# A change to a kernel

A Trainium2 kernel in Tile. Each change is traced through the code before it is run; then its result is given, and at the end why.

## The inputs

From the reference program:

~~~python
D_MODEL = 1024
BATCH = 1
SEQ = 512
DEPTH = 1
GRID_W = 64
CTX_LEN = 256
D_MIX = D_MODEL
RET_HEADS = 4
RET_WIDTH = D_MIX // 2
RET_DK = RET_WIDTH // RET_HEADS
RET_DV = RET_WIDTH // RET_HEADS
GLA_HEADS = 4
GLA_WIDTH = D_MIX - RET_WIDTH
GLA_DV = GLA_WIDTH // GLA_HEADS
GLA_DK = GLA_DV // 2
GLA_RANK = 16
GLA_GATE_NORM = 16.0
CHUNK = 64
ROPE_BASE = 10000.0
N_KEYS = 128
N_EXPERTS = N_KEYS * N_KEYS
PEER_HEADS = 8
PEER_TOPK = 16
PEER_DQ = 256
PEER_BLOCK = 128
N_MOD = 6
EPS = 1e-6
IN_SIZES = (RET_WIDTH, RET_WIDTH, RET_WIDTH, RET_WIDTH,
            GLA_HEADS * GLA_DK, GLA_HEADS * GLA_DK, GLA_WIDTH, GLA_WIDTH,
            GLA_RANK, GLA_RANK)
IN_COLS = sum(IN_SIZES)
F32 = jnp.float32
PLE_DIM = 256
D_MIX_2 = D_MODEL
CONV_WIDTH = D_MIX_2 // 2
CONV_HEADS = 8
POOL_WIDTH = D_MIX_2 - CONV_WIDTH
POOL_WINDOWS = (2, 4, 8, 16)
POOL_GROUP = POOL_WIDTH // len(POOL_WINDOWS)
IN_PROJ_WIDTH = 3 * CONV_WIDTH + POOL_WIDTH
CONV_K = 3
PEER_QDIM = 256
def setup_inputs(seed=0):
    out = dict(first_inputs(seed))
    for name, value in second_inputs(seed + 1).items():
        if name != "x":
            out[name + "_2"] = value
    return out
def setup_inputs(seed=0):
    import zlib
    import numpy as np
    out = dict(_drawn_inputs(seed))
    spreads = {}
    factors = {'norm1_w': 2.829,
     'gla_gk_bias_f': 3.721,
     'gla_gk_bias_b': 3.542,
     'g_ple_2': 7.811,
     'norm2_w': 2.708}
    for name, (base, spread) in spreads.items():
        noise = np.random.default_rng([zlib.crc32(name.encode()), seed]).standard_normal(out[name].shape)
        drawn = base * np.exp(spread * noise) if base else spread * noise
        out[name] = __import__('jax').numpy.asarray(drawn.astype(out[name].dtype))
    for name, factor in factors.items():
        out[name] = (out[name] * factor).astype(out[name].dtype)
    return out
~~~

## The kernel

This version passes the check below. Parts that the changes do not touch are left out, as marked.

~~~python
import math
from contextlib import ExitStack
import numpy as np
import concourse.bass as bass
import concourse.tile as tile
from concourse import mybir
from concourse._compat import with_exitstack
F32 = mybir.dt.float32
F32R = mybir.dt.float32r
I32 = mybir.dt.int32
U32 = mybir.dt.uint32
U8 = mybir.dt.uint8
F16 = mybir.dt.float16
BF = mybir.dt.bfloat16
AF = mybir.ActivationFunctionType
OP = mybir.AluOpType
AX = mybir.AxisListType
P = 128
T = 512
D = 1024
NT = 4
KK = 8
EPS = 1e-6
NEG = -3.0e38
COLS = {}
_o = 0
for _n, _w in (("norm1", 8), ("norm2", 8), ("bmod", 48), ("gmix", 8), ("gffn", 8), ("gple", 8),
               ("pscale", 4), ("conv", 12), ("decay", 8)):
    COLS[_n] = (_o, _o + _w)
    _o += _w
NCOLS = _o
NC54 = 54
N_KEYS = 128
ND = 384
GC = 16
NCH = ND // GC
RING = 35
RB = 6
SG = 32
JG = 8
NS0 = 2
NSP = 20
FG = 1.0
FR = 0.5
LJ = 2
EA = 6
J0 = 4
UW = 2.5
ORD = (2, 0, 1)
LH = 3
XC = (10, 11)
GS = 3
WSC = 32768.0
RECTS = ((0, 0, 1, 16), (16, 1, 1, 8), (24, 2, 2, 5), (34, 4, 4, 3), (46, 8, 8, 1))
ROW0 = [float(o + i * nb) for o, _, na, nb in RECTS for i in range(na)]
ORDER = mybir.DependencyInfo(mybir.DependencyClass.NoSync, mybir.DependencyReason.DATA)
def f32(ap):
    return ap.bitcast(F32)
@with_exitstack
def kernel_body(ctx: ExitStack, tc: tile.TileContext, A, out, dbg=None):
    nc = tc.nc
    dbg = dbg or {}
    def dump(name, ap):
        if name in dbg:
            nc.sync.dma_start(dbg[name], ap)
    def mkpool(st, name, **kw):
        return st.enter_context(tc.tile_pool(name=name, bufs=1, reuse_waits="tile", **kw))
    const = mkpool(ctx, "const")
    hpool = mkpool(ctx, "hpool")
    wraw = ctx.enter_context(tc.tile_pool(name="wraw", bufs=4))
    whl = ctx.enter_context(tc.tile_pool(name="whl", bufs=3))
    small = ctx.enter_context(tc.tile_pool(name="small", bufs=4))
    psum = ctx.enter_context(tc.tile_pool(name="psum", bufs=6, space=bass.MemoryType.PSUM))
    psumd = ctx.enter_context(tc.tile_pool(name="psumd", bufs=2, space=bass.MemoryType.PSUM))
    def bank(name="bk"):
        return psum.tile([P, 512], F32, name=name, tag="bk")
    def dbank(name="dnb"):
        return psumd.tile([P, 512], F32, name=name, tag="dnb")
    def hpair(name):
        return tuple(hpool.tile([P, KK, T], F32R, name=f"{name}{n}", tag=f"h{n}") for n in ("hi", "lo"))
    def cload(name, shape, dt=F32, src=None):
        t = const.tile(shape, dt, name=f"c_{name}", tag=f"c_{name}")
        nc.sync.dma_start(t, A[name] if src is None else src)
        return t
    def brow(name, pool, tag=None, row=0):
        t = pool.tile([P, D], F32, name=f"row_{name}_{row}", tag=tag or f"row_{name}_{row}")
        a = A[name]
        nc.sync.dma_start(t, bass.AP(tensor=a.tensor, offset=a.offset + row * D, ap=[[0, P], [1, D]]))
        return t
    ident = cload("ident", [P, P])
    cols = cload("cols", [P, NCOLS])
    iof = cload("iota128", [P, P])
    iota2 = const.tile([P, P, 2], F16, name="iota2")
    nc.vector.tensor_copy(iota2, iof.unsqueeze(2).to_broadcast([P, P, 2]))
    zero16 = const.tile([P, P], BF, name="zero16")
    nc.vector.memset(zero16, 0.0)
    def col(name, i=None):
        a, b = COLS[name]
        return cols[:, a:b] if i is None else cols[:, a + i:a + i + 1]
    mhalf = const.tile([P, 1], F32, name="mhalf")
    nc.vector.memset(mhalf, -0.5)
    const.tile([P, 8], F32, name="skew0")
    def split_to(hi, lo, src, gp=False):
        nc.scalar.copy(hi, src)
        (nc.gpsimd if gp else nc.vector).tensor_tensor(lo, src, f32(hi), OP.subtract)
    def split(raw, gp=False):
        hi = whl.tile([P, D], F32R, name="whi", tag="whi")
        lo = whl.tile([P, D], F32R, name="wlo", tag="wlo")
        split_to(hi, lo, raw, gp)
        return hi, lo
    def piece(src):
        raw = wraw.tile([P, D], F32, name="raw", tag="raw")
        nc.sync.dma_start(raw, src)
        return raw
    def stream(srcs):
        srcs = list(srcs)
        nxt = split(piece(srcs[0]))
        for i in range(len(srcs)):
            cur = nxt
            if i + 1 < len(srcs):
                nxt = split(piece(srcs[i + 1]))
            yield cur
    def mm3(o, lt, rt, start, stop):
        nc.tensor.matmul(o, lt[0], rt[0], start=start, stop=False)
        nc.tensor.matmul(o, lt[0], rt[1], start=False, stop=False)
        nc.tensor.matmul(o, lt[1], rt[0], start=False, stop=stop)
    def proj_t(o, w, ht, n0, n1):
        hi, lo = w
        for k in range(KK):
            mm3(o, (hi[:, k * P:(k + 1) * P], lo[:, k * P:(k + 1) * P]),
                (ht[0][:, k, n0:n1], ht[1][:, k, n0:n1]), k == 0, k == KK - 1)
    def hs(ht, k, t):
        return ht[0][:, k, t * P:(t + 1) * P], ht[1][:, k, t * P:(t + 1) * P]
    def proj_n(ws, outs):
        for q in range(4):
            hi, lo = next(ws)
            for o, ht, t in outs:
                for s in range(2):
                    k = 2 * q + s
                    mm3(o, hs(ht, k, t), (hi[:, s * 512:(s + 1) * 512], lo[:, s * 512:(s + 1) * 512]),
                        k == 0, k == KK - 1)
    def rstd(src, scr):
        ss = small.tile([P, 1], F32, name="ss", tag="ss")
        nc.scalar.activation(scr, src, AF.Square, accum_out=ss)
        nc.vector.tensor_scalar(ss, ss, 1.0 / D, EPS, OP.mult, OP.add)
        r = small.tile([P, 1], F32, name="rs", tag="rs")
        nc.gpsimd.tensor_tensor(r, ss, mhalf, OP.pow)
        return r
    def norm_rows(src, pool):
        xn = pool.tile([P, D], F32, name="xn", tag="xn", bufs=NT)
        r = rstd(src, xn)
        nc.vector.tensor_scalar(xn, src, r, None, OP.mult)
        return xn
    def to_t(xs, acol, bcol, ht, pool):
        n = len(xs) * P
        for k in range(KK):
            b = bank("tp")
            for i, x in enumerate(xs):
                nc.tensor.transpose(b[:, i * P:(i + 1) * P], x[:, k * P:(k + 1) * P], ident)
# ... lines 160 to 163 left out
            else:
                h = pool.tile([P, 512], F32, name="hev", tag="hev", bufs=2)
# ... lines 166 to 168 left out
    def to_tile(x, t, ht):
        ts = slice(t * P, (t + 1) * P)
        for g in range(2):
            b = dbank("tt")
            for i in range(4):
                k = 4 * g + i
                nc.tensor.transpose(b[:, i * P:(i + 1) * P], x[:, k * P:(k + 1) * P], ident)
            hi, lo = (h[:, 4 * g:4 * g + 4, ts] for h in ht)
            v = b.rearrange("p (k t) -> p k t", k=4)
            nc.scalar.copy(hi, v)
            nc.vector.tensor_tensor(lo, v, f32(hi), OP.subtract)
    res_n = [0]
    res_st = [None]
    def ctx_resid():
        res_n[0] += 1
        res_st[0] = ExitStack()
        pl = res_st[0].enter_context(tc.tile_pool(name=f"resid{res_n[0]}", bufs=1, side="right", reuse_waits="tile"))
        return pl.tile([P, NT, D], F32, name=f"xres{res_n[0]}")
    def spill(x, name):
        d = tc.dram_tile([P, NT, D], F32, name=name)
        nc.sync.dma_start(d, x)
        res_st[0].close()
        return d
    rows = []
    def rows_of(colaps, pool):
        n = len(colaps) * 8
        cs = pool.tile([P, n], F32, name="rcols")
        for i, c in enumerate(colaps):
            nc.vector.tensor_copy(cs[:, 8 * i:8 * i + 8], c)
        b = dbank("rowb")
        nc.tensor.transpose(b[0:n, 0:P], cs, ident)
        rs = pool.tile([n, P], F32, name="rrows")
        nc.scalar.copy(rs, b[0:n, 0:P])
        d = tc.dram_tile([len(colaps), D], F32, name="drows")
        nc.sync.dma_start(d.rearrange("a (k p) -> (a k) p", p=P), rs)
        rows.append(d)
    def row_of(i, pool, name):
        t = pool.tile([P, D], F32, name=name, tag=name)
        nc.sync.dma_start(t, rows[0][i:i + 1, :].to_broadcast([P, D]))
        return t
    def peer(ht, xnat, wq, keys, down, dnT, up, act_fn, xsp, gi, tag, prep):
        G = tc.dram_tile([NCH, P, N_KEYS, GC], F32, name=f"G{tag}")
        with ExitStack() as es:
            pool = lambda n, st=es: st.enter_context(tc.tile_pool(name=f"{n}{tag}", bufs=1, reuse_waits="tile"))
            keep = pool("keep")
            ids = keep.tile([P, 128], I32, name="ids")
            wts = keep.tile([P, 128], F32, name="wts")
            ast = ExitStack()
            acts = ast.enter_context(tc.tile_pool(name=f"acts{tag}", bufs=1, side="right", reuse_waits="tile"))
# ... lines 218 to 224 left out
            NA = N_KEYS - RB
            def slot(j):
                if j >= NA:
                    return actb.tile([P, ND], F32, name=f"actb{j}")
                return acts.tile([P, ND], F32, name="actv", tag="actv", bufs=RING)
            def down_j(j, gpl):
                w = split(piece(A[dnT][j]), gp=gpl)
                b = dbank()
                proj_t(b[:, :ND], w, ht, 0, ND)
                a = slot(j)
                nc.scalar.activation(a, b[:, :ND], act_fn)
                return a
            lo_on = [False]
            def early():
                for j in range(NA - NSP, NA):
                    nc.sync.dma_start(aspill[j - NA + NSP], down_j(j, lo_on[0]))
                    yield
                for j in list(range(NA, N_KEYS)) + list(range(RING)):
                    ring[j] = down_j(j, lo_on[0])
                    yield
            ev = early()
            credit = [0.0]
            def fill(n, gpl=False):
                lo_on[0] = gpl
                credit[0] += n
                while credit[0] >= 1.0:
                    credit[0] -= 1.0
                    next(ev, None)
            V = rp.tile([P, NT, 2, 8, 16], F32, name="V", tag="V")
            IX = rp.tile([P, NT, 2, 8, 16], U32, name="IX", tag="IX")
            def topk(hp, kt, qt):
                h, half = divmod(hp, 2)
                sb = bank()
                for t in range(NT):
                    nc.tensor.matmul(sb[:, t * P:(t + 1) * P], qt[:, t * P:(t + 1) * P], kt, start=True, stop=True)
                sc = r1.tile([P, T], F32, name="sc", tag="sc", bufs=2)
                nc.scalar.copy(sc, sb)
                s2 = r1.tile([P, T], F32, name="s2", tag="s2", bufs=1)
# ... lines 263 to 277 left out
            for hp in range(17):
                if hp < 16:
                    kt = r1.tile([P, P], F32, name="kt", tag="kt", bufs=3)
                    nc.sync.dma_start(kt, A[keys][hp])
                    b = bank()
                    proj_t(b, next(ws), ht, 0, T)
                    qt = r1.tile([P, T], F32, name="qt", tag="qt", bufs=2)
# ... lines 285 to 292 left out
            def tree(M, o):
                for n in (1, 2, 4):
                    nc.vector.tensor_tensor(M[:, 0:16:2 * n], M[:, 0:16:2 * n], M[:, n:16:2 * n], OP.add)
                nc.vector.tensor_tensor(o, M[:, 0], M[:, 8], OP.add)
            def route(t, box):
                IB = r2.tile([P, 2, 16, 8], BF, name="IB", tag="IB")
                DI = r2.tile([P, 2, 15, 8], BF, name="DI", tag="DI")
                nc.vector.tensor_copy(IB.rearrange("p s k h -> p s h k"), IX[:, t])
                nc.vector.tensor_tensor(DI, IB[:, :, 1:16], IB[:, :, 0:15], OP.subtract)
                C = r2.tile([P, 8, NC54], F32, name="C", tag="C")
# ... lines 303 to 308 left out
                TS = r2.tile([P, 8, 16], F32, name="TS", tag="TS")
                PX = r2.tile([P, 8, 16], U32, name="PX", tag="PX")
                C2 = r2.tile([P, 8, NC54], F32, name="C2", tag="C2")
# ... lines 312 to 325 left out
                PK = r2.tile([P, 128], BF, name="PK", tag="PK")
                nc.vector.tensor_copy(PK.rearrange("p (k h) -> p h k", h=8), PX)
                WX = r2.tile([P, 8, 16], F32, name="WX", tag="WX")
# ... lines 329 to 331 left out
                GE = r2.tile([P, 15, 128], BF, name="GE", tag="GE")
                MA = r2.tile([P, 16, 128], BF, name="MA", tag="MA")
                MB = r2.tile([P, 16, 128], BF, name="MB", tag="MB")
                i1 = r2.tile([P, 128], F32, name="i1", tag="i1")
                i2 = r2.tile([P, 128], F32, name="i2", tag="i2")
                st = r2.tile([P, 128], BF, name="st", tag="st")
# ... lines 338 to 360 left out
                sm = r2.tile([P, 8], F32, name="sm", tag="sm")
                nc.vector.tensor_reduce(sm, WX, AX.X, OP.add)
                nc.vector.reciprocal(sm, sm)
                W = wts if t == NT - 1 else r2.tile([P, 128], F32, name="W", tag="W")
# ... lines 365 to 368 left out
                if t == NT - 1:
                    t1 = r2.tile([P, 2, 128], F32, name="t1", tag="t1")
# ... lines 371 to 375 left out
                yield
                b = bank()
                for n, src in enumerate((i1, i2, W)):
                    nc.tensor.transpose(b[:, n * P:(n + 1) * P], src, ident)
                tt = r2.tile([P, 4, P], F16, name="tt", tag="tt", bufs=2)
# ... lines 381 to 384 left out
            idu = keep.tile([P, 128], I32, name="idu")
            def gen(t, tt, side):
                for c in range(P // GC):
                    stg = gp.tile([P, N_KEYS, GC], F32, name="stg", tag="stg", bufs=2)
                    for q in range(GC // 8):
# ... lines 390 to 393 left out
                        oh = [gp.tile([P, 4, P, 2], F16, name=f"oh{n}", tag=f"oh{n}", bufs=2) for n in range(4)]
# ... lines 395 to 399 left out
                        for g in range(2):
                            b = bank()
                            for i in range(4):
                                for s in range(2):
# ... lines 404 to 411 left out
            def act_j(j):
                if j < NA - NSP:
                    ring[j] = down_j(j, False)
                else:
                    a = slot(j)
                    nc.sync.dma_start(a, aspill[j - NA + NSP])
                    ring[j] = a
            boxes = [[] for _ in range(NT)]
# ... lines 420 to 431 left out
            def gather(tab, ix, s, nm):
                g = lp.tile([P, D], F32, name=nm, tag="rows", bufs=4)
                nc.gpsimd.indirect_dma_start(out=g, out_offset=None, in_=tab,
                                             in_offset=bass.IndirectOffsetOnAxis(ap=ix[:, s:s + 1], axis=0))
                return g
            lp.tile([P, 8], F32, name="skew")
            acc = [lp.tile([P, D], F32, name=f"acc{i}") for i in range(2)]
            dots = lp.tile([P, 128], F32, name="dots")
            cf = lp.tile([P, 128], F32, name="cf")
            def sparse_ops():
                for s0 in range(0, 128, SG):
                    for s in range(s0, s0 + SG):
                        g = gather(A[down], ids, s, "gd")
                        scr = lp.tile([P, D], F32, name="dscr", tag="dscr")
# ... lines 446 to 459 left out
            for _ in range(NS0):
                next(sp)
            ob = {t: [bank(f"ob{t}{f}") for f in range(2)] for t in ORD}
            def ups(t, j, wh, wl, uh, ul):
                ts = slice(t * P, (t + 1) * P)
                for lh, r in ((wh, uh), (wh, ul), (wl, uh)):
                    for f in range(2):
                        nc.tensor.matmul(ob[t][f], lh[:, ts], r[:, f * 512:(f + 1) * 512],
                                         start=j == 0 and r is uh and lh is wh,
                                         stop=j == N_KEYS - 1 and lh is wl)
            last = []
            def finish(t):
                for f in range(2):
                    cs = slice(f * 512, (f + 1) * 512)
                    o = acc[0][:, cs] if t == NT - 1 else ob[t][f]
                    if gi is not None:
                        tmp = fq.tile([P, 512], F32, name="ftmp", tag="ftmp", bufs=2)
                        nc.vector.tensor_tensor(tmp, o, grow[:, cs], OP.mult)
                        o = tmp
                    nc.vector.tensor_tensor(xo[:, t, cs], xo[:, t, cs], o, OP.add)
                fin(t)
            gt = None
            for j in range(N_KEYS):
                if j == NA:
                    for _ in sp:
                        pass
                    ast.close()
                    xo = ctx_resid()
                    for t in (NT - 1,) + ORD:
                        nc.sync.dma_start(xo[:, t, :], xsp[:, t, :])
                    fqs = ExitStack()
                    fq = fqs.enter_context(tc.tile_pool(name=f"fq{tag}", bufs=1, side="right", reuse_waits="tile"))
                    if gi is not None:
                        grow = row_of(gi, fq, "grow")
                    fin = prep(xo, fq, lp)
                    nc.vector.tensor_tensor(acc[0], acc[0], acc[1], OP.add)
                    finish(NT - 1)
                if j % JG == 0:
                    gt = lp.tile([P, NCH, JG, GC], F32, name="gt", tag="gt", bufs=2)
                    nc.sync.dma_start(gt, G[:, :, j:j + JG, :].rearrange("c i j t -> i c j t"))
                a = ring.pop(j)
                wv = lp.tile([P, NCH, GC], F32, name="wv", tag="wv", bufs=2)
                pace = nc.vector.tensor_tensor(wv, a.rearrange("p (c t) -> p c t", t=GC), gt[:, :, j % JG, :], OP.mult)
                wv = wv.rearrange("p c t -> p (c t)")
                wh = lp.tile([P, ND], F32R, name="wvh", tag="wvh", bufs=max(2, LJ))
                wl = lp.tile([P, ND], F32R, name="wvl", tag="wvl", bufs=max(2, LJ))
                nc.scalar.copy(wh, wv)
                nc.vector.tensor_tensor(wl, wv, f32(wh), OP.subtract)
                uh, ul = split(piece(A[up][j]))
                if j < N_KEYS - LJ:
                    for t in ORD:
                        ups(t, j, wh, wl, uh, ul)
                else:
                    last.append((j, wh, wl, uh, ul))
                if j + RING < NA:
                    act_j(j + RING)
                unit = lambda n: UW * n - (UW - 1) * max(0, n - (NA - RING - NSP))
                done = max(0, unit(j + 1) - unit(J0)) * (256 - NS0) / (unit(N_KEYS - EA) - unit(J0))
                while nsp[0] < min(256, NS0 + done):
                    o = next(sp, None)
                    nsp[0] += 1
                    if o is not None:
                        tc.add_manual_dep(o.ins, pace.ins.name, ORDER, reason="pace")
            for t in ORD:
                for v in last:
                    ups(t, *v)
                finish(t)
            return xo, fqs
    mc = ExitStack()
    mcp = mkpool(mc, "mc")
    MC = mcp.tile([P, 16, 2], F32, name="MC")
    MX = mcp.tile([P, 32], F32, name="MX")
    a1 = mcp.tile([P, 2, 8], F32, name="a1")
    a2col = mcp.tile([P, 8], F32, name="a2col")
    bm0 = COLS["bmod"][0]
    hx = hpair("hx")
    m1 = ExitStack()
    f1 = mkpool(m1, "f1")
    hcs = ExitStack()
    hcp = mkpool(hcs, "hcp")
    hcp.tile([P, 8], F32, name="skewc")
    hc = tuple(hcp.tile([P, KK, 256], F32R, name=f"hc{n}") for n in ("hi", "lo"))
    f1t = lambda n, w=T: f1.tile([P, w], F32, name=n)
    Rk = [f1t(f"rk{h}", 768) for h in range(4)]
    Rq = [f1t(f"rq{h}") for h in range(4)]
    f1.tile([P, 8], F32, name="skewk")
    wgk = f1.tile([P, 3, D], F32R, name="wgk", tag="RV")
    Y = [None] * 4 + [f1t(f"y{h}") for h in range(4, 8)]
    ones = f1t("ones", P)
    epsc = f1t("epsc", 1)
    lg = f1t("lg", 16)
    cos, sin = f1t("cos"), f1t("sin")
    with ExitStack() as es:
        fs = mkpool(es, "fs")
        fs.tile([P, 16], F32, name="skews")
        cT = fs.tile([P, 8, 2], F32, name="cT")
        nc.sync.dma_start(cT, A["cT"])
        nc.scalar.activation(cT, cT, AF.Silu)
        c4 = fs.tile([P, 8, 4], F32R, name="c4")
        split_to(c4[:, :, 0:2], c4[:, :, 2:4], cT)
        xsrc = [A["x"][i * P:(i + 1) * P, :] for i in range(NT)] + [A["ctx"][i * P:(i + 1) * P, :] for i in range(2)]
        xin = [fs.tile([P, D], F32, name=f"xin{i}") for i in range(6)]
        xT = fs.tile([P, KK, 768], F32, name="xT")
        def norm_in(i):
            scr = fs.tile([P, D], BF, name="sqs", tag="sqs", bufs=1)
            r = rstd(xin[i], scr)
            nc.vector.tensor_scalar(xin[i], xin[i], r, None, OP.mult)
        def tr_in(k, i0, i1, b, cp):
            for i in range(i0, i1):
                nc.tensor.transpose(b[:, (i - i0) * P:(i - i0 + 1) * P], xin[i][:, k * P:(k + 1) * P], ident)
            cp(xT[:, k, i0 * P:i1 * P], b[:, :(i1 - i0) * P])
        for i in range(NT):
            nc.sync.dma_start(xin[i], xsrc[i])
        early = [tuple(fs.tile([P, D], F32R, name=f"wlr{n}") for n in "hl"),
                 tuple(wgk[:, n, :] for n in range(2))]
        eb = [dbank("elr"), dbank("egk")]
        for n in range(16):
            g, r = divmod(n, 4)
            hf, kk = divmod(r, 2)
            if r == 0:
                mbk = bank("mbk")
            w = split(piece(A["w_modN"][n]))
            for k4 in range(4):
                for i in range(2):
                    nc.tensor.matmul(mbk[0:4, hf * 256:(hf + 1) * 256], c4[:, 4 * kk + k4, :],
                                     w[i][:, k4 * 256:(k4 + 1) * 256],
                                     start=r == 0 and k4 == 0 and i == 0, stop=r == 3 and k4 == 3 and i == 1)
            if n < NT:
                norm_in(n)
            if n in XC:
                i = NT + XC.index(n)
                nc.sync.dma_start(xin[i], xsrc[i])
            if n in (2, 3):
                i = n - 2
                split_to(early[i][0], early[i][1], piece(A["w_inT"][i]))
            if r < 3:
                continue
            for k in (2 * g, 2 * g + 1):
                tr_in(k, 0, NT, bank("tp"), nc.scalar.copy)
            mrow = fs.tile([4, 512], F32, name="mrow", tag="mrow", bufs=2)
            nc.scalar.copy(mrow, mbk[0:4, :])
            mb = bank("mcb")
            for i in range(4):
                nc.tensor.transpose(mb[:, 4 * i:4 * i + 4], mrow[:, i * P:(i + 1) * P], ident[0:4, 0:4])
            mcl = fs.tile([P, 4, 2], F32, name="mcl", tag="mcl", bufs=2)
            mv = mb[:, 0:16].rearrange("p (n c) -> p n c", c=4)
            gk = slice(2 * g, 2 * g + 2)
            nc.scalar.copy(mcl, mv[:, :, 2:4])
            nc.vector.tensor_tensor(mcl, mv[:, :, 0:2], mcl, OP.add)
            nc.vector.tensor_tensor(MC.rearrange("p (h n) c -> p h n c", h=2)[:, :, gk, :],
                                    mcl.rearrange("p (h n) c -> p h n c", h=2),
                                    cols[:, bm0:bm0 + 16].rearrange("p (h n) -> p h n", h=2)[:, :, gk].unsqueeze(3)
                                    .to_broadcast([P, 2, 2, 2]), OP.add)
            nc.vector.scalar_tensor_tensor(a1[:, :, gk], MC[:, 8 + 2 * g:10 + 2 * g, :].rearrange("p n c -> p c n"), 1.0,
                                           col("norm1")[:, gk].unsqueeze(1).to_broadcast([P, 2, 2]), OP.add, OP.mult)
            for k in (2 * g, 2 * g + 1):
                h = xT[:, k, 0:T]
                nc.vector.tensor_scalar(h, h, a1[:, 0, k:k + 1], MC[:, k, 0:1], OP.mult, OP.add)
                split_to(hx[0][:, k, :], hx[1][:, k, :], h)
            for b, w in zip(eb, early):
                for k in (2 * g, 2 * g + 1):
                    mm3(b, (w[0][:, k * P:(k + 1) * P], w[1][:, k * P:(k + 1) * P]),
                        (hx[0][:, k, :], hx[1][:, k, :]), k == 0, k == KK - 1)
        for i in range(2):
            norm_in(NT + i)
        for k in range(KK):
            tr_in(k, NT, 6, bank("tp"), nc.scalar.copy)
            h = xT[:, k, T:768]
            nc.vector.tensor_scalar(h, h, a1[:, 1, k:k + 1], MC[:, k, 1:2], OP.mult, OP.add)
            split_to(hc[0][:, k, :], hc[1][:, k, :], h)
        ebc = [bank(f"ebc{i}") for i in range(2)]
        for b, w in zip(ebc, early):
            proj_t(b[:, :256], w, hc, 0, 256)
    RV = f1.tile([P, 6, 512], F32, name="RV", tag="RV")
    nc.vector.memset(ones, 1.0 / P)
    nc.vector.memset(epsc, EPS)
    gls = ExitStack()
    gl = mkpool(gls, "gl", side="right")
    Gq = [gl.tile([P, T], F32, name=f"gq{h}") for h in range(2)]
    Gk = [gl.tile([P, 768], F32, name=f"gk{h}") for h in range(2)]
    GV = gl.tile([P, 6, 512], F32, name="GV")
    LA = gl.tile([P, 6, 512], F32, name="LA")
    lrs = ExitStack()
    lr = mkpool(lrs, "lr")
    LR = lr.tile([33, 768], F32, name="LR")
    gup = lr.tile([33, 512], F32, name="gup")
    lmin = lr.tile([P, 6, 512], F32, name="lmin")
    names = ["lr", "gk0", "gk1", "gq0", "gq1", "rk0", "rk1", "rk2", "rk3", "rq0", "rq1", "rq2", "rq3"]
    tsrc = {n: A["w_inT"][i] for i, n in enumerate(
        ["lr", "gk0", "gk1", "rk0", "rk1", "rk2", "rk3", "gq0", "gq1", "rq0", "rq1", "rq2", "rq3"])}
    seq = ([tsrc["gk1"]] + [A["w_inN"][4 + q] for q in range(4)]
           + [A["w_inN"][q] for q in range(4)] + [tsrc[n] for n in names[3:]]
           + [A["w_inT"][13 + i] for i in range(8)])
    ws = stream(seq)
    def rope(dst, b, scale):
        rot = f1.tile([P, T], F32, name="rot", tag="rot")
        nc.scalar.activation(rot[0:64], b[64:128], AF.Copy, scale=scale)
        nc.scalar.activation(rot[64:128], b[0:64], AF.Copy, scale=scale)
        nc.vector.scalar_tensor_tensor(dst, b, scale, cos, OP.mult, OP.mult)
        nc.gpsimd.tensor_tensor(rot, rot, sin, OP.mult)
        nc.vector.tensor_tensor(dst, dst, rot, OP.add)
    def tproj(kind):
        bc = None
        if kind in ("lr", "gk0"):
            b, bc = eb.pop(0), ebc.pop(0)
        else:
            w = next(ws)
            b = dbank()
            proj_t(b, w, hx, 0, T)
            if kind[:2] in ("gk", "rk"):
                bc = dbank()
                proj_t(bc[:, :256], w, hc, 0, 256)
        if kind == "lr":
            nc.scalar.copy(LR[0:32, 256:768], b[0:32])
            nc.scalar.copy(LR[0:32, 0:256], bc[0:32, :256])
            return
        i = int(kind[2])
        if kind[:2] == "gk":
            nc.scalar.copy(Gk[i][:, 256:768], b)
            nc.scalar.copy(Gk[i][:, 0:256], bc[:, :256])
        elif kind[:2] == "rk":
            nc.scalar.activation(Rk[i][:, 0:256], bc[:, :256], AF.Copy, scale=P ** -0.5)
            rope(Rk[i][:, 256:768], b, P ** -0.5)
        elif kind[:2] == "gq":
            nc.scalar.activation(Gq[i], b, AF.Copy, scale=0.125)
        else:
            rope(Rq[i], b, 1.0)
    nc.sync.dma_start(gup, A["gup"])
    nc.vector.memset(LR[32:33, :], 1.0)
    nc.sync.dma_start(cos, A["cos"])
    nc.sync.dma_start(sin, A["sin"])
    tproj("lr")
    tproj("gk0")
    nc.scalar.activation(lg[:, 8:16], col("decay"), AF.Abs)
    nc.scalar.activation(lg[:, 8:16], lg[:, 8:16], AF.Exp, scale=-1.0)
    nc.scalar.activation(lg[:, 8:16], lg[:, 8:16], AF.Ln, bias=1.0)
    nc.vector.scalar_tensor_tensor(lg[:, 0:8], col("decay"), 0.0, lg[:, 8:16], OP.min, OP.subtract)
    nc.vector.tensor_scalar(lg[:, 8:16], lg[:, 0:8], -1.0, None, OP.mult)
    for c in range(6):
        b = bank()
        nc.tensor.matmul(b, LR[:, c * P:(c + 1) * P], gup, start=True, stop=True)
        nc.scalar.activation(LA[:, c, :], b, AF.Abs)
        nc.vector.tensor_scalar(lmin[:, c, :], b, 0.0, None, OP.min)
    nc.scalar.activation(LA, LA, AF.Exp, scale=-1.0)
    nc.scalar.activation(LA, LA, AF.Ln, bias=1.0)
    nc.vector.tensor_tensor(LA, lmin, LA, OP.subtract)
    nc.vector.tensor_scalar(LA, LA, 1.0 / 16.0, None, OP.mult)
    tproj("gk1")
    for dst in (GV, RV):
        bs = [(bank(), hc, 0), (bank(), hc, 1)] + [(bank(), hx, t) for t in range(NT)]
        proj_n(ws, bs)
        for c, (b, _, _) in enumerate(bs):
            nc.scalar.copy(dst[:, c, :], b)
    lrs.close()
    gws = ExitStack()
    gw = mkpool(gws, "gw", side="right")
    trif = gw.tile([P, 2, P], F32, name="trif")
    nc.sync.dma_start(trif, A["tri"])
    midc = gw.tile([P, 4], F32, name="midc")
    nc.sync.dma_start(midc, A["midc"])
    cmask = gw.tile([P, 2, P], U8, name="cmask")
    cmf = gw.tile([P, 2, P], F32, name="cmf", tag="kn")
    nc.sync.dma_start(cmf, A["cmask"])
    nc.vector.tensor_copy(cmask, cmf)
    pmt = [gw.tile([P, 2, 2, P], F32, name=f"pm{i}") for i in range(4)]
    for i in range(4):
        nc.gpsimd.memset(pmt[i], 0.0)
    order = ((0, 1, 2, 3, 4, 5), (1, 0, 5, 4, 3, 2))
    def head_ms(o, sq):
        nc.scalar.activation(sq, o, AF.Square)
        ms = bank()
        nc.tensor.matmul(ms, ones, sq, start=True, stop=True)
        return ms
    def rsqrt_into(dst, srcs):
        for d, m in zip(dst, srcs):
            nc.scalar.activation(d, m, AF.Ln, bias=epsc)
        for d in dst:
            nc.scalar.activation(d, d, AF.Exp, scale=-0.5)
    def gla():
        for pr in range(2):
            EP, EN, FA, KN, SP = [], [], [], [], []
            for d in range(2):
                c0 = d * 256 + pr * P
                dx, dc = bank(), bank()
                for c in range(6):
                    o = dc[:, c * P:(c + 1) * P] if c < 2 else dx[:, (c - 2) * P:(c - 1) * P]
                    nc.tensor.matmul(o, LA[:, c, c0:c0 + P], trif[:, d, :], start=True, stop=True)
                for c in range(6):
                    nc.tensor.matmul(dc[:, 256 + 2 * c:258 + 2 * c], LA[:, c, c0:c0 + P], midc[:, 2 * d:2 * d + 2],
                                     start=True, stop=True)
                ep = gw.tile([P, 768], F32, name=f"ep{d}", tag=f"ep{d}")
                en = gw.tile([P, 768], F32, name=f"en{d}", tag=f"en{d}")
                em = gw.tile([P, 12], F32, name=f"em{d}", tag=f"em{d}")
                fac = gw.tile([P, 6], F32, name=f"fac{d}", tag=f"fac{d}")
                nc.scalar.activation(en[:, :256], dc[:, :256], AF.Exp, scale=-1.0)
                nc.scalar.activation(en[:, 256:], dx, AF.Exp, scale=-1.0)
                nc.scalar.activation(ep[:, :256], dc[:, :256], AF.Exp)
                nc.scalar.activation(em, dc[:, 256:268], AF.Exp)
                nc.scalar.activation(ep[:, 256:], dx, AF.Exp)
                nc.vector.tensor_tensor(en, Gk[pr], en, OP.mult)
                last = P - 1 if d == 0 else 0
                for i in range(1, 6):
                    c, pc = order[d][i], order[d][i - 1]
                    nc.vector.tensor_tensor(fac[:, i:i + 1], ep[:, pc * P + last:pc * P + last + 1],
                                            em[:, 2 * c:2 * c + 1], OP.mult)
                nc.vector.tensor_tensor(ep[:, 256:], Gq[pr], ep[:, 256:], OP.mult)
                EP.append(ep)
                EN.append(en)
                FA.append(fac)
                yield
            for d in range(2):
                kb, kb2 = bank(), bank()
                for i in range(5):
                    pc = order[d][i]
                    nc.tensor.transpose(kb[:, i * P:(i + 1) * P] if i < 4 else kb2[:, :P],
                                        EN[d][:, pc * P:(pc + 1) * P], ident)
                kn = gw.tile([P, 5, P], F32, name="kn", tag="kn")
# ... lines 777 to 781 left out
                S = {}
                for i in range(5):
                    if i % 2 == 0:
                        ub = bank()
                    u = ub[:, (i % 2) * 256:(i % 2) * 256 + 256]
                    pc, c = order[d][i], order[d][i + 1]
                    nc.tensor.matmul(u, kn[:, i, :], GV[:, pc, pr * 256:(pr + 1) * 256], start=True, stop=True)
                    st = gw.tile([P, P], F32, name=f"S{d}_{i}", tag=f"S{d}_{i}")
# ... lines 790 to 801 left out
                yield
            obs = [bank("gob") for _ in range(2)]
            def scores(c2):
                pms = []
                for s in range(2):
                    rr = slice(64 * s, 64 * s + 64)
                    sb = bank()
                    for i in range(4):
                        c, d = c2 + i // 2, i % 2
# ... lines 811 to 833 left out
            sq = [f1.tile([P, T], F32, name="hsq", tag="hsq"),
                  gw.tile([P, 5, P], F32, name="kn", tag="kn").rearrange("p a b -> p (a b)")[:, 0:T]]
# ... lines 836 to 839 left out
    def masks(h, pl):
        tm = pl.tile([P, 896], F32, name="tm", tag="tm", bufs=1 if pl is fr0 else 2)
        nc.vector.tensor_scalar(tm, rt, lg[:, h:h + 1], None, OP.mult)
        nc.vector.scalar_tensor_tensor(tm, rt, lg[:, 12 + h:13 + h], tm, OP.mult, OP.min)
        nc.scalar.activation(tm, tm, AF.Exp)
        nc.vector.tensor_tensor(tm[:, 384:512], tm[:, 384:512], ident, OP.add)
        cm = pl.tile([P, 2, 640], F32, name="cm", tag="cm", bufs=1 if pl is fr0 else 2)
        nc.scalar.activation(cm[:, 0], rt[:, 256:896], AF.Exp, scale=lg[:, h:h + 1], bias=bf[:, h:h + 1])
        nc.scalar.activation(cm[:, 1], rt[:, 256:896], AF.Exp, scale=lg[:, 12 + h:13 + h], bias=bf[:, 4 + h:5 + h])
        nc.vector.tensor_tensor(cm[:, 0], cm[:, 0], cm[:, 1], OP.add)
        return tm, cm
    def ret():
        mk = mk0
        for h in range(4):
            tm, cm = mk
            ob = bank("rob")
            def score(j):
                sb = bank()
                nc.tensor.matmul(sb, Rk[h][:, j * P:(j + 1) * P], Rq[h], start=True, stop=True)
                ps = fr0.tile([P, T], F32, name="ps", tag="ps", bufs=2)
                if j < 2:
                    m = cm[:, 0, 128 - 128 * j:640 - 128 * j]
                else:
                    m = tm[:, 384 - 128 * (j - 2):896 - 128 * (j - 2)]
                nc.vector.tensor_tensor(ps, sb, m, OP.mult)
                return ps
# ... lines 866 to 877 left out
    def steps(it, n):
        for _ in range(n):
            next(it, None)
    g = gla()
    for n in names[3:5]:
        tproj(n)
    for n in names[5:9]:
        tproj(n)
        steps(g, GS)
    hcs.close()
    fr0s = ExitStack()
    fr0 = mkpool(fr0s, "fr0")
    rt = fr0.tile([P, 896], F32, name="rt")
    nc.sync.dma_start(rt, A["rtab"])
    bf = fr0.tile([P, 8], F32, name="bf")
    nc.vector.tensor_scalar(bf[:, 0:4], lg[:, 0:4], 256.0, None, OP.mult)
    nc.vector.tensor_scalar(bf[:, 4:8], lg[:, 4:8], 512.0, None, OP.mult)
    for n in names[9:]:
        tproj(n)
        steps(g, GS)
    mk0 = masks(0, fr0)
# ... lines 899 to 905 left out
    for h in range(4):
        Y[h] = fr.tile([P, T], F32, name=f"y{h}")
    MS = [fr.tile([P, T], F32, name=f"ms{h}") for h in range(4)]
    GT = [fr.tile([P, T], F32, name=f"gt{h}") for h in range(8)]
    sx = brow("cc", fr, row=0)
    nc.scalar.activation(sx, sx, AF.Silu)
    def modcol(n):
        w = piece(A["w_modT"][n])
        scr = fr.tile([P, D], BF, name="mscr", tag="mscr")
        nc.vector.scalar_tensor_tensor(scr, w, 1.0, sx, OP.mult, OP.mult, accum_out=MX[:, n:n + 1])
    r = ret()
    next(r)
    for n in range(8):
        for i in range(4):
            modcol(4 * n + i)
        b = dbank()
        proj_t(b, next(ws), hx, 0, T)
        nc.scalar.copy(GT[n], b)
# ... lines 924 to 943 left out
    for i in range(NT):
        nc.sync.dma_start(xres[:, i, :], A["x"][i * P:(i + 1) * P, :])
    ples = tc.dram_tile([P, NT, D], F32, name="ples")
    with ExitStack() as es:
# ... lines 948 to 950 left out
        pt = fo.tile([P, 2, T], F32, name="pt")
        nc.sync.dma_start(pt, A["pT"])
        fo.tile([P, 8], F32, name="skewp")
        pth = fo.tile([P, 2, T], F32R, name="pth")
        ptl = fo.tile([P, 2, T], F32R, name="ptl")
# ... lines 956 to 959 left out
        for f in range(2):
            cs = slice(f * 512, (f + 1) * 512)
            bs = [(bank(), y, t) for t in range(NT)]
            proj_n(ws, bs)
            for b, _, t in bs:
                tmp = fo.tile([P, 512], F32, name="otmp", tag="otmp", bufs=2)
# ... lines 966 to 969 left out
        for f in range(2):
            hi, lo = next(ws)
            for t in range(NT):
                b = dbank()
                for k in range(2):
                    mm3(b, (pth[:, k, t * P:(t + 1) * P], ptl[:, k, t * P:(t + 1) * P]),
                        (hi[:, k * 512:(k + 1) * 512], lo[:, k * 512:(k + 1) * 512]), k == 0, k == 1)
                pv = fo.tile([P, 512], F32, name="pv", tag="pv", bufs=2)
                nc.scalar.copy(pv, b)
                nc.sync.dma_start(ples[:, t, f * 512:(f + 1) * 512], pv)
        dump("x1", xres)
        xsp = spill(xres, "xsp1")
# ... lines 982 to 985 left out
        xl = hpool.tile([P, D], F32, name="xl", tag="xl")
# ... lines 987 to 993 left out
    def prep2(xo, fq, lp):
# ... lines 995 to 998 left out
        def half(b, w, n0, n1):
            proj_t(b[:, n0:n1], w, ht, n0, n1)
        def fin(t):
            x = xo[:, t, :]
            xw = fq.tile([P, D], F32, name="xw", tag="xw", bufs=2)
            nc.vector.tensor_tensor(xw, x, nf, OP.mult)
            h = fq.tile([P, D], F32, name="xh", tag="xh", bufs=2)
            m1, m2, v1, v2 = (small.tile([P, 1], F32, name=n, tag=n) for n in ("ss", "ss2", "sq1", "sq2"))
            r1, r2 = (small.tile([P, 1], F32, name=n, tag=n) for n in ("rs", "rs2"))
# ... lines 1008 to 1017 left out
            if t == ORD[0]:
                for i in range(LH):
                    if i < 2:
                        w = tuple(lp.tile([P, D], F32, name="wx", tag="rows", bufs=4).bitcast(F32R) for _ in range(2))
                        split_to(w[0], w[1], piece(A["w_in2T"][seq2[i]]))
                    else:
                        w = split(piece(A["w_in2T"][seq2[i]]))
                    b = bank()
                    ws.append(w)
                    blks.append(b)
# ... lines 1028 to 1035 left out
    with ExitStack() as es:
        f3 = mkpool(es, "g3")
        hx = hm[0]
        icnt = f3.tile([P, 4, T], F32, name="icnt")
        nc.sync.dma_start(icnt, A["icnt"])
        pw = f3.tile([P, 4, P], F32, name="pw")
        nc.sync.dma_start(pw, A["pool_w"])
        Y = [f3.tile([P, T], F32, name=f"y2{k}") for k in range(8)]
        ws = stream([A["w_in2T"][n] for n in seq2[LH:]] + [A["w_o2"][i] for i in range(8)])
        def blk():
            if blks:
                return blks.pop(0)
            b = bank()
            proj_t(b, next(ws), hx, 0, T)
            return b
        def pooled(g, po):
            pb = dbank()
            nc.tensor.matmul(pb, pw[:, g, :], po, start=True, stop=True)
            nc.scalar.activation(Y[4 + g], pb, AF.Copy, scale=col("pscale", g))
        pend = None
        for i in range(4):
            bu = blk()
            w = 2 << i
            u = f3.tile([P, T + 16], F32, name="pu", tag="pu", bufs=2)
# ... lines 1060 to 1062 left out
            while k < w:
                nx = f3.tile([P, T + 16], F32, name="pa", tag="pa", bufs=3)
# ... lines 1065 to 1067 left out
            po = f3.tile([P, T], F32, name="po", tag="po", bufs=2)
# ... lines 1069 to 1071 left out
            v = f3.tile([P, T], F32, name="cv", tag="cv", bufs=2)
# ... lines 1073 to 1075 left out
            z = f3.tile([P, T + 2], F32, name="cz", tag="cz", bufs=2)
            nc.gpsimd.memset(z, 0.0)
            nc.vector.tensor_tensor(z[:, 1:T + 1], bc, v, OP.mult)
            yv = f3.tile([P, T], F32, name="cy", tag="cy", bufs=2)
# ... lines 1080 to 1088 left out
        for f in range(2):
            cs = slice(f * 512, (f + 1) * 512)
            bs = [(bank(), y, t) for t in range(NT)]
            proj_n(ws, bs)
            for b, _, t in bs:
# ... lines 1094 to 1101 left out
        xl = hpool.tile([P, D], F32, name="xl2", tag="xl")
        nc.vector.tensor_tensor(xl, xs[NT - 1], grow, OP.mult)
    hp = []
    def prep3(xo, fq, lp):
        gp = brow("rows", fq, row=3)
        hp.append(hpair("hp"))
        def fin(t):
            x = xo[:, t, :]
            h = fq.tile([P, D], F32, name="xh", tag="xh", bufs=2)
            r = rstd(x, h)
            nc.vector.scalar_tensor_tensor(h, x, r, gp, OP.mult, OP.mult)
            to_tile(h, t, hp[0])
        return fin
    xres, fqs = peer(hx2, xl, "w_q2T", "keys2T", "eu", "euT", "ev", AF.Gelu_apprx_tanh, xsp, None, "2", prep3)
    dump("x4", xres)
    with ExitStack() as es:
        f0 = mkpool(es, "t0")
        wp = []
        f0.tile([P, 8], F32, name="skewg")
        for i in range(8):
            w = tuple(f0.tile([P, D], F32R, name=f"wp{i}{n}") for n in ("h", "l"))
            split_to(w[0], w[1], piece(A["w_pg"][i]))
            wp.append(w)
        pp = f0.tile([P, NT, D], F32, name="pp")
        nc.sync.dma_start(pp, ples)
        gf = brow("rows", f0, row=4)
        for t in (NT - 1,) + ORD:
            sq = small.tile([P, 2], F32, name="sq", tag="sq")
            for f in range(2):
                cs = slice(f * 512, (f + 1) * 512)
                b = bank()
                proj_n(iter(wp[4 * f:4 * f + 4]), [(b, hp[0], t)])
                x = xres[:, t, cs]
                g = f0.tile([P, 512], F32, name="gate", tag="gate", bufs=2)
# ... lines 1136 to 1139 left out
            ss, r = (small.tile([P, 1], F32, name=n, tag=n) for n in ("ss", "rs"))
# ... lines 1141 to 1143 left out
            for f in range(2):
                x = xres[:, t, f * 512:(f + 1) * 512]
                nc.vector.scalar_tensor_tensor(x, x, r, gf[:, f * 512:(f + 1) * 512], OP.mult, OP.mult)
                nc.sync.dma_start(out[t * P:(t + 1) * P, f * 512:(f + 1) * 512], x)
    fqs.close()
    res_st[0].close()
    mc.close()
def _tblk(w):
    n = w.shape[1] // P
    return w.reshape(KK, P, n, P).transpose(2, 1, 0, 3).reshape(n, P, D)
def _nblk(w):
    k, n = w.shape[0] // 256, w.shape[1] // 512
    return w.reshape(k, 2, P, n, 512).transpose(3, 0, 2, 1, 4).reshape(n * k, P, D)
def _vcol(v):
    return v.reshape(-1, P).T
def _experts(A, dn, up, d, u):
    A[dn] = d
    A[dn + "T"] = d.reshape(N_KEYS, N_KEYS, KK, P).transpose(1, 3, 2, 0).reshape(N_KEYS, P, D)
    A[up] = u.reshape(N_KEYS, N_KEYS, D).transpose(1, 0, 2)
def _prep(i):
    f = np.float32
    g = {k: np.asarray(v) for k, v in i.items()}
    A = {}
# ... lines 1167 to 1180 left out
    sp = np.split(w, np.cumsum([512, 512, 512, 512, 256, 256, 512, 512]), axis=1)
    rq, rk, rv, rg, gq, gk, gv, gg, lr = sp
    lr = np.concatenate([lr, np.zeros((D, P - 32), f)], axis=1)
    A["w_inT"] = _tblk(np.concatenate([lr, gk, rk, gq, rq, rg, gg], axis=1))
    A["w_inN"] = _nblk(np.concatenate([rv, gv], axis=1))
    gup = np.zeros((33, 512), f)
    gup[0:16, 0:256] = g["gla_gk_up_f"][0]
# ... lines 1188 to 1223 left out
def kernel(**inputs):
# ... lines 1225 to 1228 left out
    for name, a in _prep(inputs).items():
        arrays[f"in_{name}"] = a
        aps[name] = nc.dram_tensor(f"in_{name}", a.shape, mybir.dt.from_np(a.dtype), kind="ExternalInput").ap()
    o = nc.dram_tensor("out_0_dram", (T, D), F32, kind="ExternalOutput").ap()
# ... lines 1233 to 1237 left out
~~~

## The check

Each version is built for the chip and then run in the instruction-level simulator with its race detector on. The run must end, and the outputs must be finite and agree with the reference within bounds. A version can fail by a data race, a semaphore race, a deadlock, NaN or inf, wrong values, a read of memory that it has not written, or a refusal by the build. The simulator fills memory that was never written with NaN and refuses most reads of bytes that still belong to an earlier tile. Tile gives a tile its slot at its first write; tiles of one tag take their slots in the order in which the code first writes them, while other ready work may be reordered; a deadlock over slots is found when the kernel is built.

## Change 1, to the kernel above

~~~diff
--- before.py
+++ after.py
@@ -48,7 +48,6 @@
 UW = 2.5
 ORD = (2, 0, 1)
 LH = 3
-XC = (10, 11)
 GS = 3
 WSC = 32768.0
 RECTS = ((0, 0, 1, 16), (16, 1, 1, 8), (24, 2, 2, 5), (34, 4, 4, 3), (46, 8, 8, 1))
@@ -541,9 +540,9 @@
     hc = tuple(hcp.tile([P, KK, 256], F32R, name=f"hc{n}") for n in ("hi", "lo"))
     f1t = lambda n, w=T: f1.tile([P, w], F32, name=n)
     Rk = [f1t(f"rk{h}", 768) for h in range(4)]
-    Rq = [f1t(f"rq{h}") for h in range(4)]
     f1.tile([P, 8], F32, name="skewk")
     wgk = f1.tile([P, 3, D], F32R, name="wgk", tag="RV")
+    wgl = f1.tile([P, 2, D], F32R, name="wgl", tag="RQ")
     Y = [None] * 4 + [f1t(f"y{h}") for h in range(4, 8)]
     ones = f1t("ones", P)
     epsc = f1t("epsc", 1)
@@ -571,8 +570,8 @@
         for i in range(NT):
             nc.sync.dma_start(xin[i], xsrc[i])
         early = [tuple(fs.tile([P, D], F32R, name=f"wlr{n}") for n in "hl"),
-                 tuple(wgk[:, n, :] for n in range(2))]
-        eb = [dbank("elr"), dbank("egk")]
+                 tuple(wgk[:, n, :] for n in range(2)), tuple(wgl[:, n, :] for n in range(2))]
+        eb = [dbank("elr"), dbank("egk"), bank("egl")]
         for n in range(16):
             g, r = divmod(n, 4)
             hf, kk = divmod(r, 2)
@@ -586,10 +585,10 @@
                                      start=r == 0 and k4 == 0 and i == 0, stop=r == 3 and k4 == 3 and i == 1)
             if n < NT:
                 norm_in(n)
-            if n in XC:
-                i = NT + XC.index(n)
-                nc.sync.dma_start(xin[i], xsrc[i])
-            if n in (2, 3):
+            if n == 15:
+                for i in (NT, NT + 1):
+                    nc.sync.dma_start(xin[i], xsrc[i])
+            if n in (2, 3, 4):
                 i = n - 2
                 split_to(early[i][0], early[i][1], piece(A["w_inT"][i]))
             if r < 3:
@@ -627,10 +626,12 @@
             h = xT[:, k, T:768]
             nc.vector.tensor_scalar(h, h, a1[:, 1, k:k + 1], MC[:, k, 1:2], OP.mult, OP.add)
             split_to(hc[0][:, k, :], hc[1][:, k, :], h)
-        ebc = [bank(f"ebc{i}") for i in range(2)]
+        ebc = [bank(f"ebc{i}") for i in range(3)]
         for b, w in zip(ebc, early):
             proj_t(b[:, :256], w, hc, 0, 256)
     RV = f1.tile([P, 6, 512], F32, name="RV", tag="RV")
+    RQ = f1.tile([P, 4, T], F32, name="RQ", tag="RQ")
+    Rq = [RQ[:, h, :] for h in range(4)]
     nc.vector.memset(ones, 1.0 / P)
     nc.vector.memset(epsc, EPS)
     gls = ExitStack()
@@ -647,7 +648,7 @@
     names = ["lr", "gk0", "gk1", "gq0", "gq1", "rk0", "rk1", "rk2", "rk3", "rq0", "rq1", "rq2", "rq3"]
     tsrc = {n: A["w_inT"][i] for i, n in enumerate(
         ["lr", "gk0", "gk1", "rk0", "rk1", "rk2", "rk3", "gq0", "gq1", "rq0", "rq1", "rq2", "rq3"])}
-    seq = ([tsrc["gk1"]] + [A["w_inN"][4 + q] for q in range(4)]
+    seq = ([A["w_inN"][4 + q] for q in range(4)]
            + [A["w_inN"][q] for q in range(4)] + [tsrc[n] for n in names[3:]]
            + [A["w_inT"][13 + i] for i in range(8)])
     ws = stream(seq)
@@ -660,7 +661,7 @@
         nc.vector.tensor_tensor(dst, dst, rot, OP.add)
     def tproj(kind):
         bc = None
-        if kind in ("lr", "gk0"):
+        if eb:
             b, bc = eb.pop(0), ebc.pop(0)
         else:
             w = next(ws)
@@ -690,6 +691,7 @@
     nc.sync.dma_start(sin, A["sin"])
     tproj("lr")
     tproj("gk0")
+    tproj("gk1")
     nc.scalar.activation(lg[:, 8:16], col("decay"), AF.Abs)
     nc.scalar.activation(lg[:, 8:16], lg[:, 8:16], AF.Exp, scale=-1.0)
     nc.scalar.activation(lg[:, 8:16], lg[:, 8:16], AF.Ln, bias=1.0)
@@ -704,7 +706,6 @@
     nc.scalar.activation(LA, LA, AF.Ln, bias=1.0)
     nc.vector.tensor_tensor(LA, lmin, LA, OP.subtract)
     nc.vector.tensor_scalar(LA, LA, 1.0 / 16.0, None, OP.mult)
-    tproj("gk1")
     for dst in (GV, RV):
         bs = [(bank(), hc, 0), (bank(), hc, 1)] + [(bank(), hx, t) for t in range(NT)]
         proj_n(ws, bs)
~~~

### Trace

1. The hunks, in order.
 - `XC` goes.
 - The four `Rq` tiles go. `wgl` `[P, 2, D]` F32R arrives in pool `f1`, tag `RQ`.
 - `early` gets a third pair, the two rows of `wgl`, and `eb` a third bank `egl` from `psum` (tag `bk`, 6 bufs).
 - The context loads of `xin[4]` and `xin[5]` move from n=10 and 11 to n=15. The splits of early weights now run at `n in (2, 3, 4)`.
 - `ebc` takes 3 banks. `RQ` `[P, 4, T]` takes tag `RQ`, and `Rq[h]` becomes `RQ[:, h, :]`.
 - `seq` loses `tsrc["gk1"]`, `tproj` tests `if eb:`, and `tproj("gk1")` moves up beside `gk0`.

2. `XC`. Its printed uses are the definition and the block at n=10 and 11, and both are removed. The omitted lines cannot be checked. No printed reference is left dangling.

3. Space in `f1`. The old `Rq` was 4 × 512 × 4 = 8192 bytes per partition. `wgl` is 2 × 1024 × 4 = 8192 and `RQ` is 4 × 512 × 4 = 8192, and the two share one slot of tag `RQ` (bufs=1). The growth is zero.

4. Does `RQ` overwrite `wgl` too early? The matmuls that read `wgl` are the `mm3` calls in the n loop and `proj_t(b[:, :256], w, hc, 0, 256)` on `ebc[2]`. `RQ` is first written by `rope(Rq[i], b, 1.0)` for `rq0`, long after those in code order. Both tiles carry the same tag, so the later one gets the slot only when the earlier one is released. The slice `RQ[:, h, :]` is `[P, 512]`, the shape that `rope` writes and `score` reads as `Rq[h]`. No fault in this reuse.

5. PSUM banks. `egl` is first written at n=3 and stays live until `tproj("gk1")`. During the n loop the other `bk` tiles are `mbk`, the `tp` pairs and `mcb`, all short-lived and evacuated by `nc.scalar.copy` or VectorE. With `egl` holding one slot, five remain for them.
 After the loop, `ebc` holds three more, so four of six are held and two are free. The next code that touches them is `tproj("lr")`, `tproj("gk0")`, `tproj("gk1")`, and each pops and copies out one `eb` and one `ebc`. None of the three needs a new bank. The `LA` banks are requested only after that. No cycle over slots appears.

6. Accumulation flags for `egl`. It opens with `k == 0` at g=0 and closes with `k == KK - 1` at g=3, alone in its bank. The skill page on PSUM says that a first matmul's clear covers only its own 2 KiB bank in the quadrants it writes, so the groups in `mbk` and `elr` leave it alone. Sound.

7. Stream order. Before, the first item of `seq` served `tproj("gk1")`, and the four blocks of `GV` followed. Now `if eb:` is true for exactly three calls (`eb` lengths 3, 2, 1), namely `lr`, `gk0` and `gk1`, and none calls `next(ws)`. The first `proj_n(ws, bs)` then takes `w_inN[4..7]` for `GV`. The later `tproj(names[3])` takes `gq0` with its own weights. The count agrees.

8. Which weight lands in `early[2]`? At n=4, i = 2, so `A["w_inT"][2]` is loaded. The concatenation `[lr, gk, rk, ...]` makes block 2 `gk1`. The block is the right one.

9. Context loads. At n=15 both `xin[4]` and `xin[5]` are loaded, and `norm_in(NT + i)` reads them after the loop. In the loop, `tr_in(k, 0, NT, ...)` reads only `xin[0..3]`. Written before read.

10. Is `wgl` written before its first reader? The loop by hand:
 - n=0: g=0, r=0. `mbk` is allocated, no split, `continue`.
 - n=1: r=1, `continue`.
 - n=2: r=2. `split_to(early[0][0], early[0][1], piece(A["w_inT"][0]))`, then `continue`.
 - n=3: g=0, r=3. `split_to(early[1]...)` for block 1. `if r < 3` is false, so the body goes on: `tr_in` for k=0 and 1, `mrow`, `MC`, `a1`, `hx[.][:, 0:2, :]`, and then `for b, w in zip(eb, early):`.

11. In that last loop at n=3, `eb` and `early` both have three entries, so `zip` yields the third pair: `b` = `egl` and `w` = (`wgl[:, 0, :]`, `wgl[:, 1, :]`). For k=0 it issues `mm3(b, (w[0][:, 0:128], w[1][:, 0:128]), ...)`, and for k=1 the same with columns 128:256. These matmuls read `wgl` as the stationary operand.

12. Who has written `wgl` by then? Its only writer is `split_to(early[2][0], early[2][1], ...)`, guarded by `n in (2, 3, 4)` with `i = n - 2`, so i=2 comes at n=4. That is one trip after the read. `hx` and the other two pairs are ready at n=3 and `wgl` is not. No memset or other write of tag `RQ` precedes it.

13. Could the scheduler put the n=4 write ahead of the n=3 read? The dependency between them is a write after a read, taken in traced order. The write is held behind those matmuls, never in front of them. The read finds a tile that has had no first write and so holds no data.

14. Later trips: at n=7 (k=2,3), n=11 (k=4,5) and n=15 (k=6,7) `wgl` is filled and right. The k=0 and k=1 terms of the query-side `gk1` sum are still the unwritten ones. `ebc[2]` is computed after the loop from the full weights and is right.

15. Operand legality: `split_to` writes F32R through ScalarE and VectorE into SBUF, as for `wgk`, and the matmul output goes to PSUM. Nothing illegal for the engines.

16. Weighing. The one fault is at n=3: four stationary slices of `wgl` (hi and lo, for k=0 and 1) are read before the only write, at n=4. It is in the traced order and so certain on every schedule. The memory is unwritten and filled with NaN, so NaN in `Gk[1]` would follow, but the unwritten read comes first. The builder might instead object to reading a tile that has no slot, which is a lesser possibility. The forecast is a failure by a read of memory that was never written.

Verdict before the run: it reads memory that it has not written, or goes out of bounds (chance of passing: 2 in 100).

### Result

The version read memory that it had not written, or went out of bounds.

~~~text
RuntimeError: Attempt to read data for sbuf tensor wgl_113 (id: 25) accessed memory that's uninitialized
~~~

## Trying a fix

Steps 10 to 12 already found this fault. The tensor `wgl_113` (id 25) in the message is the `wgl` of `early[2]`: `mm3` reads it at n=3, and its only fill comes at n=4. A repair must finish all three fills before the n=3 `zip`; filling at n=1, 2 and 3 does so with one split per trip.

~~~diff
--- before.py
+++ after.py
@@ -589,6 +589,6 @@
                 for i in (NT, NT + 1):
                     nc.sync.dma_start(xin[i], xsrc[i])
-            if n in (2, 3, 4):
-                i = n - 2
+            if n in (1, 2, 3):
+                i = n - 1
                 split_to(early[i][0], early[i][1], piece(A["w_inT"][i]))
             if r < 3:
~~~

At n=1, 2 and 3, `i` is 0, 1 and 2, so blocks 0, 1 and 2 are all split before the first `mm3` that reads them, including k=0 and k=1 of `egl`. No tile is added. Four held banks of six, as step 5 counts, leave room until the three `tproj` calls empty them. The remaining risk is a fault that the NaN read hid, in the shared `RQ` slot or in left-out lines. A pass is likely. Chance of passing: 89 in 100.

The patched version passed the check.

The patched version passed, so no second fault stood behind the first in this check; it was not run on a chip. The patch cures the fault: `wgl` holds its data before `mm3` reads it, and the change's third early weight stays in full. No order is added beyond placing each split one trip earlier. The text before the run is too strict where it says that a repair must finish all three fills before the n=3 `zip`. The third sum could also be left out of that `zip` and issued for all eight `k` once `wgl` is filled.

## Why change 1 failed

The deciding rule is that the bytes which a plain matmul (not a transpose) reads must have been written before it; the check's text lists a read of memory that the version has not written as a failure. Before the change, `early` had two entries, filled at n=2 and n=3, both ahead of the n=3 `zip`.

A chip would be harmed too (not run): the k=0 and k=1 terms of `egl` would multiply whatever bytes the slot held, and nothing recomputes them before `tproj("gk1")` copies the bank into `Gk[1]`.

The trace in hindsight. The forecast was right, and by the real cause: steps 10 to 12 decided it. The result settles the doubt in step 16 whether the builder would object first: the kernel was built and the simulator refused the read. The patched version keeps the `RQ` tag, the `egl` bank, the three `ebc` banks, the shortened `seq` and the context loads at n=15, so the closures in steps 3 to 9 are borne out for the simulator. Step 2 left the omitted lines open for `XC`, and the build raised nothing about it.

To carry over. When an entry is added to a list of buffers that is filled one per trip and consumed whole by a `zip` inside the same loop, compare the trip that fills the last entry with the first trip that consumes the list.
